# A change to a kernel

A Trainium2 kernel in raw Bass for eight cores. Each change is traced through the code before it is run; then its result is given, and at the end why.

## The inputs

From the reference program:

~~~python
D_MODEL = 1024
BATCH = 8
SEQ = 2048
DEPTH = 2
DEC_BATCH = 128
DEC_SEQ = 1
PAST_LEN = 16384
PAGE_SIZE = 128
D_MIX = D_MODEL
W_A = D_MIX // 2
W_B = D_MIX - W_A
POOL_WINDOWS = (2, 4, 8, 16)
N_POOL_GROUPS = len(POOL_WINDOWS)
POOL_GROUP_DIM = W_A // N_POOL_GROUPS
POOL_BUF = max(POOL_WINDOWS) - 1
CHUNK = 128
N_HEADS_B = 4
HEAD_DIM_B = W_B // N_HEADS_B
D_IN = 2 * W_A + 3 * W_B
EPS = 1e-6
kernel_name = "hymba_pool_chunkmlp_step"
def setup_inputs(seed: int = 0) -> dict:
    key = jax.random.key(seed)
    ks = jax.random.split(key, 12)
    nrm = jax.random.normal
    return {
        "x_prompt": nrm(ks[0], (BATCH, SEQ, D_MODEL), jnp.float32),
        "x_sample": nrm(ks[1], (DEC_BATCH, DEC_SEQ, D_MODEL), jnp.float32),
        "state_pool": nrm(ks[2], (DEPTH, DEC_BATCH, POOL_BUF, W_A), jnp.float32),
        "norm_g": 1.0 + 0.1 * nrm(ks[3], (DEPTH, D_MODEL), jnp.float32),
        "w_in": nrm(ks[4], (DEPTH, D_MODEL, D_IN), jnp.float32) * D_MODEL ** -0.5,
        "w_pool": nrm(ks[5], (DEPTH, N_POOL_GROUPS, POOL_GROUP_DIM, POOL_GROUP_DIM), jnp.float32) * POOL_GROUP_DIM ** -0.5,
        "pool_scale": 1.0 + 0.1 * nrm(ks[6], (DEPTH, W_A), jnp.float32),
        "v_norm_g": 1.0 + 0.1 * nrm(ks[7], (DEPTH, W_B), jnp.float32),
        "w_s": nrm(ks[8], (DEPTH, N_HEADS_B, CHUNK, CHUNK), jnp.float32) * CHUNK ** -0.5,
        "b_s": 1.0 + 0.1 * nrm(ks[9], (DEPTH, N_HEADS_B, CHUNK), jnp.float32),
        "w_out": nrm(ks[10], (DEPTH, D_MIX, D_MODEL), jnp.float32) * D_MIX ** -0.5,
        "final_norm_g": 1.0 + 0.1 * nrm(ks[11], (D_MODEL,), jnp.float32),
    }
~~~

## The kernel

This version passes the check below. Parts that the changes do not touch are left out, as marked.

~~~python
import numpy as np
from contextlib import ExitStack
import concourse.bass as bass
import concourse.mybir as mybir
from concourse.bass_utils import run_bass_kernel_spmd
F32 = mybir.dt.float32
BF16 = mybir.dt.bfloat16
AF = mybir.ActivationFunctionType
ALU = mybir.AluOpType
AX = mybir.AxisListType
PE, ACT, DVE, POOL, SP = "tensor", "scalar", "vector", "gpsimd", "sync"
ENGS = (PE, ACT, DVE, POOL, SP)
NCORES = 8
D = 1024
SEQ = 2048
WA = 512
WB = 512
DIN = 2560
NS = 16
PB = 15
EPS = 1e-6
RD = D ** -0.5
RV = 128 ** -0.5
TPG = 4
GT = TPG * 128
NG = SEQ // GT
NSLOT = 8
NT = SEQ // 128
NHB = 3
HALO = 16
AW = HALO + GT
NCPK = 16 + 8 + 64
C_AIN, C_AGATE, C_U, C_V, C_BGATE = 0, 512, 1024, 1536, 2048
WINDOWS = (2, 4, 8, 16)
def _flat(xs):
    out = []
    for x in xs:
        if isinstance(x, (list, tuple)):
            out.extend(_flat(x))
        else:
            out.append(x)
    return out
class Buf:
    __slots__ = ("name", "writer", "readers")
    def __init__(self, name):
        self.name = name
        self.writer = None
        self.readers = []
class Op:
    __slots__ = ("eng", "fn", "deps", "dma", "tok", "used", "group")
    def __init__(self, eng, fn, dma=None, group=False):
        self.eng = eng
        self.fn = fn
        self.deps = []
        self.dma = dma
        self.group = group
        self.tok = None
        self.used = False
class Sched:
    def __init__(self):
        self.ops = {e: [] for e in ENGS}
        self.all = []
    def emit(self, eng, fn, reads=(), writes=(), deps=(), dma=None, group=False):
        op = Op(eng, fn, dma, group)
        reads = _flat(reads)
        writes = _flat(writes)
        dd = []
        for b in reads:
            if b.writer is not None:
                dd.append(b.writer)
        for b in writes:
            dd.extend(b.readers)
            if b.writer is not None:
                dd.append(b.writer)
        dd.extend(d for d in deps if d is not None)
        seen = set()
        for d in dd:
            if d is op or id(d) in seen:
                continue
            if d.eng == PE and eng == PE and d.dma is None:
                continue
            seen.add(id(d))
            d.used = True
            op.deps.append(d)
        for b in reads:
            b.readers.append(op)
        for b in writes:
            b.writer = op
            b.readers = []
        self.ops[eng].append(op)
        self.all.append(op)
        return op
    def resolve(self):
        keys = {}
        dma_cnt = {}
        group_ops = {}
        for e in ENGS:
            cnt = 0
            for op in self.ops[e]:
                if op.dma is not None:
                    dma_cnt[op.dma] = dma_cnt.get(op.dma, 0) + 16
                    op.tok = (op.dma, dma_cnt[op.dma])
                    keys[op.dma] = None
                    if op.group:
                        group_ops.setdefault(op.dma, []).append(op)
                elif op.used:
                    cnt += 1
                    op.tok = (e, cnt)
                    keys[e] = None
        for k, ops in group_ops.items():
            for op in ops:
                op.tok = (k, dma_cnt[k])
        return keys
    def run_engine(self, e, h, sems):
        waited = {}
        for op in self.ops[e]:
            for d in op.deps:
                key, val = d.tok
                if waited.get(key, 0) < val:
                    h.wait_ge(sems[key], val)
                    waited[key] = val
            ins = op.fn(h)
            if op.dma is not None:
                ins.then_inc(sems[op.dma], 16)
            elif op.used:
                ins.then_inc(sems[e], 1)
class Banks:
    def __init__(self, tensors, tag):
        self.t = tensors
        self.bufs = [Buf(f"{tag}{i}") for i in range(len(tensors))]
        self.nxt = 0
    def alloc(self):
        i = self.nxt
        self.nxt = (self.nxt + 1) % len(self.t)
        return self.t[i], self.bufs[i]
def build_program():
    nc = bass.Bass("TRN2", target_bir_lowering=False)
    S = Sched()
    def din(name, shape):
        return nc.dram_tensor(name, list(shape), F32, kind="ExternalInput").ap()
    def dout(name, shape):
        return nc.dram_tensor(name, list(shape), F32, kind="ExternalOutput").ap()
    x_d = din("x", [SEQ, D])
    xs_d = din("xs", [NS, D])
    st_d = din("st", [2, NS, PB, WA])
    win_d = din("win_h", [2, 5, 128, 4096])
    wpool_d = din("wpool_h", [2, 128, 512])
    psc_d = din("pool_scale", [2, WA])
    vng_d = din("vng_h", [2, 128, WB])
    bsr_d = din("bsr_h", [128, 258])
# ... lines 151 to 158 left out
    ys_d = dout("ys", [NS, D])
    pp_d = dout("pp", [2, PB, WA])
    pso_d = dout("pso", [2, NS, PB, WA])
    cvp_d = dout("cvp", [2, 128, WB])
    cvs_d = dout("cvs", [2, NS, WB])
    with ExitStack() as es:
        def sb(name, shape, dt):
            return es.enter_context(nc.sbuf_tensor(name, list(shape), dt))
        def ps(name, shape, dt):
            return es.enter_context(nc.psum_tensor(name, list(shape), dt))
# ... lines 169 to 200 left out
        hTs = sb("hTs", [128, 8, NS], BF16)
        wb = sb("wb", [NS, 16], F32)
        ws00 = wb[:, 0:8].rearrange("p (l g o) -> p l g o", l=2, g=4)
        bs0 = wb[:, 8:16].rearrange("p (l g o) -> p l g o", l=2, g=4)
        smp = sb("smp", [128, D], F32)
        smpb = sb("smpb", [128, D], BF16)
        Q = [slice(32 * q, 32 * q + NS) for q in range(4)]
        xs_sb = smp[Q[0], :]
        ssum = smp[Q[1], :]
        ains = smp[Q[2], 0:512]
        sga_s = smp[Q[2], 512:1024]
        s_s = smp[Q[3], 0:512]
        sgb_s = smp[Q[3], 512:1024]
        vns = vnf[Q[0], :]
        tmp_s = vnf[Q[1], :]
        psc_bc = vnf[Q[2], :]
        sq_s = vnf[Q[3], :]
        hbs = smpb[Q[1], :]
        mixs = smpb[Q[2], :]
        ds_s = smpb[Q[3], 0:512]
# ... lines 221 to 236 left out
        bankT = Banks(pT, "pT")
        bankF = Banks(pF, "pF")
        B = {}
        ALIAS = {
# ... lines 241 to 246 left out
        def buf(name):
            if name in ALIAS:
                return [buf(n) for n in ALIAS[name]]
            if name not in B:
                B[name] = Buf(name)
            return B[name]
        ctr = {"c": 0, "c4": 0, "ok": 0, "dk": 0}
        def nxt_ctr(k):
            v = ctr[k]
            ctr[k] += 1
            return v
        def _okey():
            return f"out{nxt_ctr('ok')}"
        def ldma(out_ap, in_ap, wbuf, deps=(), eng=SP):
            return S.emit(eng, lambda h, o=out_ap, i=in_ap: h.dma_start(out=o, in_=i), writes=[wbuf],
                          dma=f"c{nxt_ctr('dk')}", deps=deps)
        def load_tile(t, deps=(), eng=SP):
            slot = t % NSLOT
            r0 = t * 128
            return S.emit(eng, lambda h, s=slot, r=r0: h.dma_start(out=xg[:, s, :], in_=x_d[r:r + 128, :]),
                          writes=[buf(f"x{slot}")], dma=f"xl{slot}" if eng == SP else f"xp{slot}", deps=deps)
        def bc(row, n=128):
            return row.broadcast_to([n, row.shape[1]])
        stage_ops = []
        WIN_ORDER = (C_V, C_AIN, C_AGATE, C_BGATE, C_U)
        PIECES = {(0, C_V): 4, (0, C_AIN): 2}
        wop = {}
        def wdma(out_ap, in_ap, wb, key, deps=()):
            wop[key] = S.emit(POOL, lambda h, o=out_ap, i=in_ap: h.dma_start(out=o, in_=i), writes=[wb], dma=key, deps=deps)
        def load_win(l, cb):
            src = win_d[l, cb // 512].rearrange("p (k e) -> p k e", k=8)
            n = PIECES.get((l, cb), 1)
            for j in range(n):
                ks = slice(j * 8 // n, (j + 1) * 8 // n)
                wdma(win[l][:, cb // 512, ks, :], src[:, ks, :], wbufs(l, cb, ks.start, ks.stop), f"w{l}_{cb}_{j}")
        def wbufs(l, cb, k0=0, k1=8):
            return [buf(f"win{l}_{cb}_{q}") for q in range(k0 // 2, k1 // 2)]
        def load_wpool(l):
            wdma(wpool[:, l, :, :], wpool_d[l].rearrange("c (g d) -> c g d", g=4), buf(f"wpool{l}"), f"wpool{l}")
        def load_wout(l, halves=(0, 1), deps=()):
            for hf in halves:
                wdma(wout[l][:, hf, :, :], wout_d[l, hf].rearrange("p (k e) -> p k e", k=8),
                     buf(f"wout{l}_{hf}"), f"wout{l}_{hf}", deps)
        def stage(*a, **k):
            stage_ops.append(ldma(*a, **k))
# ... lines 292 to 307 left out
        load_tile(4, eng=POOL)
        load_tile(5, eng=POOL)
        load_wout(0, (1,))
        load_tile(6, eng=POOL)
        load_tile(7, eng=POOL)
# ... lines 313 to 331 left out
        def prep_ws(l):
            stage_ops.append(S.emit(DVE, lambda h: h.tensor_tensor(
                out=wsT[:, l, :, :], in0=wsf[l], in1=mask.unsqueeze(1).broadcast_to([128, 4, 128]), op=ALU.mult),
                reads=[buf(f"wsf{l}"), buf("mask")], writes=[buf(f"wsT{l}")]))
        def prep_bias():
            bb = buf("bsf")
            S.emit(DVE, lambda h: h.tensor_copy(out=bhi, in_=bsf), reads=[bb], writes=[buf("bhi")])
            S.emit(DVE, lambda h: h.tensor_copy(out=bhif, in_=bhi), reads=[buf("bhi")], writes=[buf("bhif")])
            S.emit(DVE, lambda h: h.tensor_tensor(out=bsf, in0=bsf, in1=bhif, op=ALU.subtract),
                   reads=[bb, buf("bhif")], writes=[bb])
            S.emit(DVE, lambda h: h.tensor_copy(out=blo, in_=bsf), reads=[bb], writes=[buf("blo")])
            S.emit(DVE, lambda h: h.tensor_scalar(out=bhif, in0=bhi, scalar1=m01[:, 0:1], scalar2=None, op0=ALU.mult),
                   reads=[buf("bhi"), bb, buf("blo")], writes=[buf("bhif")])
            S.emit(DVE, lambda h: h.scalar_tensor_tensor(out=bias2[:, :, :].rearrange("p l i -> p (l i)"), in0=blo,
                                                         scalar=m01[:, 1:2], in1=bhif, op0=ALU.mult, op1=ALU.add),
                   reads=[buf("blo"), buf("bhif"), bb], writes=[buf("bias2")])
        def state_sum(l, g):
            q = slice(32 * g, 32 * g + 32)
            stage_ops.append(S.emit(DVE, lambda h: h.tensor_reduce(
                out=red[q, l, :], in_=st_sb[l][q, 16 - WINDOWS[g]:PB, :].rearrange("p r j -> p j r"), axis=AX.X, op=ALU.add),
                reads=[buf(f"st_sb{l}")], writes=[buf(f"red{l}{g}")]))
        def state_move():
            sv = ssum.rearrange("p (l c) -> p l c", l=2)
            for c in range(8):
                stage_ops.append(S.emit(SP, lambda h, c=c: h.dma_start(out=sv[:, :, 64 * c:64 * c + 64],
                                                                       in_=red[16 * c:16 * c + 16, :, :]),
                                        reads=[buf(f"red{l}{c // 2}") for l in range(2)], writes=[buf(f"ssum_{c}")],
                                        dma=f"c{nxt_ctr('dk')}"))
        def xslot(G, i):
            return (G * TPG + i) % NSLOT
        def xbuf(G, i):
            return buf(f"x{xslot(G, i)}")
        def xap(G, i):
            return xg[:, xslot(G, i), :]
        def rstd_ops(src_ap, src_bufs, n_feat, nparts=128, no_pool=False):
            c = nxt_ctr("c")
            cb_ = buf(f"ssx_{c}")
            S.emit(ACT, lambda h: h.activation(out=junk[0:nparts, 0:n_feat], in_=src_ap, func=AF.Square, scale=RD,
                                               accum_out=ssx[0:nparts, c:c + 1]),
                   reads=list(src_bufs) + [buf("ssx")], writes=[cb_, buf("vscr")])
            rb = buf(f"rsx_{c}")
            if no_pool:
                S.emit(ACT, lambda h: h.activation(out=rsx[0:nparts, c:c + 1], in_=ssx[0:nparts, c:c + 1], func=AF.Sqrt,
                                                   bias=epsb[0:nparts, 0:1]),
                       reads=[cb_, buf("epsb")], writes=[rb])
                S.emit(DVE, lambda h: h.reciprocal(out=rsx[0:nparts, c:c + 1], in_=rsx[0:nparts, c:c + 1]),
                       reads=[rb], writes=[rb])
                return c, rb
            rstd_from(c, cb_, rb, nparts)
            return c, rb
        def rstd_from(c, cb_, rb, nparts=128):
            pool_rsqrt(rsx[0:nparts, c:c + 1], ssx[0:nparts, c:c + 1], nhalf[0:nparts, 0:1], [cb_], [rb])
        def pool_rsqrt(out, ms, expo, rd, wr):
            S.emit(POOL, lambda h: h.tensor_scalar(out=out, in0=ms, scalar1=EPS, scalar2=None, op0=ALU.add), reads=rd, writes=wr)
            S.emit(POOL, lambda h: h.tensor_tensor(out=out, in0=out, in1=expo, op=ALU.pow), reads=wr + [buf("nhalf")],
                   writes=wr)
        def idle_mm(n, dep=None):
            def f(h):
                r = None
                for _ in range(n):
                    r = h.matmul(out=pF[5][:, :], lhsT=mix[:, 0, 0:128], rhs=mix[:, 0, :], start=True, stop=True)
                return r
            S.emit(PE, f, reads=[buf("mix0")], writes=[bankF.bufs[5]], deps=[dep])
        def norm_first(i):
            xa = xap(0, i)
            sq = len(S.all)
            c, rb = rstd_ops(xa, [xbuf(0, i)], D, no_pool=True)
            if i < 2:
                S.emit(DVE, lambda h: h.tensor_scalar(out=hb[:, i % NHB, :], in0=xa, scalar1=rsx[:, c:c + 1], scalar2=None,
                                                      op0=ALU.mult),
                       reads=[xbuf(0, i), rb], writes=[buf(f"hb{i % NHB}")])
            else:
                S.emit(ACT, lambda h: h.activation(out=hb[:, i % NHB, :], in_=xa, func=AF.Copy, scale=rsx[:, c:c + 1]),
                       reads=[xbuf(0, i), rb], writes=[buf(f"hb{i % NHB}")])
            return S.all[sq]
        class Norm:
            def __init__(self, G):
                self.G = G
                self.c0 = ctr["c"]
                ctr["c"] += TPG
            def square(self, i):
                xa = xap(self.G, i)
                c = self.c0 + i
                S.emit(ACT, lambda h: h.activation(out=junk[:, 0:D], in_=xa, func=AF.Square, scale=RD, accum_out=ssx[:, c:c + 1]),
                       reads=[xbuf(self.G, i), buf("ssx")], writes=[buf(f"ssx_{c}"), buf("vscr")])
            def rstd(self, i0=0, n=TPG):
                c = self.c0 + i0
                cs = [buf(f"ssx_{c + j}") for j in range(n)]
                rs = [buf(f"rsx_{c + j}") for j in range(n)]
                pool_rsqrt(rsx[:, c:c + n], ssx[:, c:c + n], nhalf[:, 0:n], cs, rs)
            def scale(self, i):
                xa = xap(self.G, i)
                c = self.c0 + i
                S.emit(ACT, lambda h: h.activation(out=hb[:, i % NHB, :], in_=xa, func=AF.Copy, scale=rsx[:, c:c + 1]),
                       reads=[xbuf(self.G, i), buf(f"rsx_{c}")], writes=[buf(f"hb{i % NHB}")])
        def norm_tr(G, l, i):
            j = i % NHB
            pt, ptb = bankT.alloc()
            def f_tr(h):
                r = None
                for k in range(8):
                    r = h.transpose(out=pt[:, k * 128:(k + 1) * 128], in_=hb[:, j, k * 128:(k + 1) * 128],
                                    identity=ident[:, :])
                return r
            S.emit(PE, f_tr, reads=[buf(f"hb{j}"), buf("ident")], writes=[ptb])
            S.emit(DVE, lambda h: h.tensor_tensor(out=hT[:, :, i * 128:(i + 1) * 128],
                                                  in0=pt[:, :].rearrange("p (k t) -> p k t", k=8),
                                                  in1=gT[:, l, :].unsqueeze(2).broadcast_to([128, 8, 128]), op=ALU.mult),
                   reads=[ptb, buf(f"gT{l}")], writes=[buf(f"hT{i}")])
        def norm_dt(i):
            j = i % NHB
            S.emit(ACT, lambda h: h.dma_start_transpose(out=hT[:, :, i * 128:(i + 1) * 128], in_=hb[:, j, :]),
                   reads=[buf(f"hb{j}")], writes=[buf(f"hT{i}")], dma=f"tr{i}")
        def norm_g(l, i0, n=1):
            hbufs = [buf(f"hT{i}") for i in range(i0, i0 + n)]
            def f(h):
                r = None
                for k in range(8):
                    c = slice(i0 * 128, (i0 + n) * 128)
                    r = h.tensor_scalar(out=hT[:, k, c], in0=hT[:, k, c], scalar1=gT[:, l, k:k + 1], scalar2=None, op0=ALU.mult)
                return r
            S.emit(DVE, f, reads=hbufs + [buf(f"gT{l}")], writes=hbufs)
        HALVES = ((0, 4), (4, 8))
        def proj(l, cb, out_ap, pfb, lhsT, rhs, hbufs, parts=HALVES):
            for k0, k1 in parts:
                def f(h, k0=k0, k1=k1):
                    r = None
                    for k in range(k0, k1):
                        r = h.matmul(out=out_ap, lhsT=lhsT(k), rhs=rhs(k), start=(k == 0), stop=(k == 7))
                    return r
                S.emit(PE, f, reads=hbufs + wbufs(l, cb, k0, k1), writes=[pfb])
        def proj_fm(l, col0, bank=None, parts=HALVES):
            cb = (col0 // 512) * 512
            pf, pfb = bank or bankF.alloc()
            proj(l, cb, pf[:, 0:GT], pfb, lambda k: win[l][:, cb // 512, k, col0 - cb:col0 - cb + 128], lambda k: hT[:, k, :],
                 [buf(f"hT{i}") for i in range(TPG)], parts)
            return pf, pfb
        def proj_tm(l, i, col0, bank=None, parts=HALVES):
            pf, pfb = bank or bankF.alloc()
            proj(l, col0, pf[:, :], pfb, lambda k: hT[:, k, i * 128:(i + 1) * 128],
                 lambda k: win[l][:, col0 // 512, k, :], [buf(f"hT{i}")], parts)
            return pf, pfb
        def colmm(l, lhsT, jobs, reads):
            pf, pfb = bankF.alloc()
            def f(h):
                r = None
                for k in range(8):
                    for q, rhs in enumerate(jobs):
                        w = rhs(k)
                        r = h.matmul(out=pf[Q[q], 0:w.shape[-1]], lhsT=lhsT(k), rhs=w, start=(k == 0), stop=(k == 7))
                return r
            S.emit(PE, f, reads=reads, writes=[pfb])
            return pf, pfb
        def pooling(G, l, g):
            w = WINDOWS[g]
            sl = g % 2
            ab = buf(f"a_sb{sl}")
            ahb = buf(f"a_halo{sl}")
            a = a_sb[:, sl, :]
            PENG = DVE if g >= 2 else POOL
            S.emit(PENG, lambda h: h.tensor_copy(out=a_sb[:, sl, 0:HALO], in_=halo[:, l, g, :]),
                   reads=[buf(f"halo{l}_{g}")], writes=[ahb])
            if g == 0:
                S.emit(POOL, lambda h: h.tensor_tensor(out=d_sb[:, 0, :], in0=a_sb[:, sl, HALO - 1:AW - 1],
                                                       in1=a_sb[:, sl, HALO:AW], op=ALU.subtract),
                       reads=[ab, ahb], writes=[buf("d0")])
                S.emit(POOL, lambda h: h.tensor_copy(out=halo[:, l, g, :], in_=a_sb[:, sl, GT:AW]),
                       reads=[ab], writes=[buf(f"halo{l}_{g}")])
                if G == 0:
                    S.emit(POOL, lambda h: h.memset(d_sb[:, 0, 0:1], 0.0), writes=[buf("d0")])
                return
            T0, T1 = (Tp if g == 1 else Tt)[:, 0, :], (Tp if g == 1 else Tt)[:, 1, :]
            tb = [buf("Tp0"), buf("Tp1")] if g == 1 else [buf("T0"), buf("T1")]
            src, srcb = a, [ab, ahb]
            shift = 1
            c_from = HALO - (w - 1) + 1
            for s_ in range(g + 1):
                dst = (T0, T1)[s_ % 2]
                dstb = tb[s_ % 2]
                S.emit(PENG, lambda h, dst=dst, src=src, c0=c_from, sh=shift: h.tensor_tensor(
                    out=dst[:, c0:AW], in0=src[:, c0:AW], in1=src[:, c0 - sh:AW - sh], op=ALU.add),
                    reads=srcb, writes=[dstb])
                src, srcb = dst, [dstb]
# ... lines 515 to 519 left out
            S.emit(DVE, lambda h, src=src: h.scalar_tensor_tensor(
                out=d_sb[:, g, :], in0=src[:, HALO:AW], scalar=1.0 / w, in1=a_sb[:, sl, HALO:AW],
                op0=ALU.mult, op1=ALU.subtract),
                reads=srcb + [ab], writes=[buf(f"d{g}")])
            if G == 0:
                S.emit(DVE, lambda h, src=src: h.tensor_tensor(out=fix_t[:, :], in0=src[:, HALO:HALO + 16],
                                                               in1=invcnt[:, g, :], op=ALU.mult),
                       reads=srcb + [buf("invcnt")], writes=[buf("fix_t")])
                S.emit(DVE, lambda h: h.tensor_tensor(out=d_sb[:, g, 0:16], in0=fix_t[:, :], in1=a_sb[:, sl, HALO:HALO + 16],
                                                      op=ALU.subtract),
                       reads=[buf("fix_t"), ab], writes=[buf(f"d{g}")])
        def v_stats(l, pf, pfb, sq, sqb, nparts=128):
            S.emit(ACT, lambda h: h.activation(out=sq, in_=pf[0:nparts, :], func=AF.Square, scale=RV), reads=[pfb], writes=[sqb])
            c = nxt_ctr("c4")
            sb_ = buf(f"ss4_{c}")
            S.emit(DVE, lambda h: h.tensor_reduce(out=ss4[0:nparts, c, :], in_=sq.rearrange("p (h d) -> p h d", h=4),
                                                  axis=AX.X, op=ALU.add),
                   reads=[sqb, buf("ss4")], writes=[sb_])
            rb = buf(f"rs4_{c}")
            pool_rsqrt(rs4[0:nparts, c, :], ss4[0:nparts, c, :], nhalf[0:nparts, :], [sb_], [rb])
            return c, rb
        def v_scale(l, pf, pfb, c, rb, out, outb, nparts=128):
            def f(h):
                r = None
                for hh in range(4):
                    s = slice(hh * 128, (hh + 1) * 128)
                    r = h.scalar_tensor_tensor(out=out[:, s], in0=pf[0:nparts, s], scalar=rs4[0:nparts, c, hh:hh + 1],
                                               in1=vg_bc[0:nparts, l, s], op0=ALU.mult, op1=ALU.mult)
                return r
            S.emit(DVE, f, reads=[pfb, rb, buf(f"vg_bc{l}")], writes=[outb])
        def v_tile(G, l, i, pf, pfb):
            c, rb = v_stats(l, pf, pfb, vscr[:, :], buf("vscr"))
            def stage2():
                if not (G == NG - 1 and i == TPG - 1):
                    v_scale(l, pf, pfb, c, rb, vn_sb[:, i, :], buf(f"vn{i}"))
                else:
                    v_scale(l, pf, pfb, c, rb, vnf[:, :], buf("vnf"))
                    S.emit(DVE, lambda h: h.tensor_copy(out=vn_sb[:, i, :], in_=vnf[:, :]), reads=[buf("vnf")],
                           writes=[buf(f"vn{i}")])
                    S.emit(SP, lambda h: h.dma_start(out=cvp_d[l], in_=vnf[:, :]), reads=[buf("vnf")], dma=_okey())
            return stage2
        xsb = buf("xs")
        smp_st = {}
        def transpose_s(src, srcb, q, nk, dst, dstb, l=None):
            pt, ptb = bankT.alloc()
            def f(h):
                r = None
                for k in range(nk):
                    r = h.transpose(out=pt[:, k * NS:(k + 1) * NS], in_=src[:, k * 128:(k + 1) * 128],
                                    identity=ident[Q[q], 32 * q:32 * q + NS])
                return r
            S.emit(PE, f, reads=[srcb, buf("ident")], writes=[ptb])
            pv = pt[:, 0:nk * NS].rearrange("p (k t) -> p k t", k=nk)
            if l is None:
                S.emit(DVE, lambda h: h.tensor_copy(out=dst, in_=pv), reads=[ptb], writes=[dstb])
            else:
                S.emit(DVE, lambda h: h.tensor_tensor(out=dst, in0=pv, in1=gT[:, l, :].unsqueeze(2).broadcast_to([128, 8, NS]),
                                                      op=ALU.mult), reads=[ptb, buf(f"gT{l}")], writes=[dstb])
        def s_square(l):
            c = nxt_ctr("c")
            smp_st[l] = c
            S.emit(ACT, lambda h: h.activation(out=junk[0:NS, 0:D], in_=xs_sb, func=AF.Square, scale=RD, accum_out=ssx[0:NS, c:c + 1]),
                   reads=[xsb, buf("ssx")], writes=[buf(f"ssx_{c}"), buf("vscr")])
        def s_rstd(l):
            c = smp_st[l]
            rstd_from(c, buf(f"ssx_{c}"), buf(f"rsx_{c}"), NS)
        def s_scale(l):
            c = smp_st[l]
            S.emit(ACT, lambda h: h.activation(out=hbs, in_=xs_sb, func=AF.Copy, scale=rsx[0:NS, c:c + 1]),
                   reads=[xsb, buf(f"rsx_{c}")], writes=[buf("hbs")])
            S.emit(SP, lambda h: h.dma_start(out=psc_bc, in_=bc(psc_d[l:l + 1, :], NS)), writes=[buf("psc_bc")],
                   dma=f"pscbc{l}")
        def s_tr(l):
            transpose_s(hbs, buf("hbs"), 1, 8, hTs[:, :, :], buf("hTs"), l)
        S_BLOCKS = (C_V, C_AGATE, C_AIN, C_BGATE)
        def s_proj(l):
            smp_st[l, "p"] = colmm(l, lambda k: hTs[:, k, :],
                                   [lambda k, c=c: win[l][:, c // 512, k, :] for c in S_BLOCKS],
                                   [buf("hTs")] + [b for c in S_BLOCKS for b in wbufs(l, c)])
        def s_a(l):
            pa, pab = smp_st[l, "p"]
            S.emit(ACT, lambda h: h.copy(out=ains, in_=pa[Q[2], :]), reads=[pab], writes=[buf("ains")])
            S.emit(SP, lambda h: h.dma_start(out=pso_d[l][:, PB - 1, :], in_=ains), reads=[buf("ains")], dma=_okey())
            for g in range(4):
                w = WINDOWS[g]
                s = slice(g * 128, (g + 1) * 128)
                S.emit(DVE, lambda h, s=s, w=w: h.tensor_scalar(out=tmp_s[:, s], in0=ains[:, s], scalar1=(1.0 / w - 1.0),
                                                                scalar2=None, op0=ALU.mult),
                       reads=[buf("ains")], writes=[buf("tmp_s")])
            for g in range(4):
                w = WINDOWS[g]
                s = slice(g * 128, (g + 1) * 128)
                S.emit(DVE, lambda h, s=s, w=w, g=g: h.scalar_tensor_tensor(
                    out=ds_s[:, s], in0=ssum[:, l * 512 + g * 128:l * 512 + (g + 1) * 128], scalar=1.0 / w,
                    in1=tmp_s[:, s], op0=ALU.mult, op1=ALU.add),
                    reads=[buf(f"ssum_{c}") for c in range(8)] + [buf("tmp_s")], writes=[buf("ds_s")])
        def s_v(l):
            pv, pvb = smp_st[l, "p"]
            c, rb = v_stats(l, pv, pvb, sq_s, buf("sq_s"), NS)
            v_scale(l, pv, pvb, c, rb, vns, buf("vns"), NS)
            S.emit(SP, lambda h: h.dma_start(out=cvs_d[l], in_=vns), reads=[buf("vns")], dma=_okey())
            def f_s(h):
                r = None
                for hh in range(4):
                    s = slice(hh * 128, (hh + 1) * 128)
                    r = h.tensor_scalar(out=s_s[:, s], in0=vns[:, s], scalar1=ws00[:, l, hh, :], scalar2=bs0[:, l, hh, :],
                                        op0=ALU.mult, op1=ALU.add)
                return r
            S.emit(DVE, f_s, reads=[buf("vns"), buf("ws00"), buf("bs0")], writes=[buf("s_s")])
        def s_gate(l, ab):
            dst, db = ((sga_s, buf("sga_s")), (sgb_s, buf("sgb_s")))[ab]
            pg, pgb = smp_st[l, "p"]
            S.emit(ACT, lambda h: h.activation(out=dst, in_=pg[Q[(1, 3)[ab]], :], func=AF.Silu), reads=[pgb], writes=[db])
        def s_u(l):
            pu, pub = colmm(l, lambda k: hTs[:, k, :],
                            [lambda k, q=q: win[l][:, C_U // 512, k, 128 * q:128 * q + 128] for q in range(4)],
                            [buf("hTs")] + wbufs(l, C_U))
            def f_u(h):
                r = None
                for q in range(4):
                    s = slice(128 * q, 128 * q + 128)
                    r = h.tensor_tensor(out=sgb_s[:, s], in0=pu[Q[q], 0:128], in1=sgb_s[:, s], op=ALU.mult)
                return r
            S.emit(DVE, f_u, reads=[pub, buf("sgb_s")], writes=[buf("sgb_s")])
            S.emit(DVE, lambda h: h.tensor_tensor(out=mixs[:, WA:D], in0=sgb_s, in1=s_s, op=ALU.mult),
                   reads=[buf("sgb_s"), buf("s_s")], writes=[buf("mixs")])
            transpose_s(ds_s, buf("ds_s"), 3, 4, dsT[:, :, :], buf("dsT"))
        def s_pool(l):
            pP, pPb = bankF.alloc()
            def f_pl(h):
                r = None
                for g in range(4):
                    r = h.matmul(out=pP[0:NS, g * 128:(g + 1) * 128], lhsT=dsT[:, g, :], rhs=wpool[:, l, g, :],
                                 start=True, stop=True)
                return r
            S.emit(PE, f_pl, reads=[buf("dsT"), buf(f"wpool{l}")], writes=[pPb])
            S.emit(DVE, lambda h: h.tensor_tensor(out=psc_bc, in0=pP[0:NS, :], in1=psc_bc, op=ALU.mult),
                   reads=[pPb, buf("psc_bc")], writes=[buf("psc_bc")])
            S.emit(DVE, lambda h: h.tensor_tensor(out=mixs[:, 0:WA], in0=psc_bc, in1=sga_s, op=ALU.mult),
                   reads=[buf("psc_bc"), buf("sga_s")], writes=[buf("mixs")])
        def s_mix(l):
            transpose_s(mixs, buf("mixs"), 2, 8, mixTs[:, :, :], buf("mixTs"))
        def s_out(l):
            pf, pfb = colmm(l, lambda k: mixTs[:, k, :],
                            [lambda k, q=q: wout[l][:, q // 2, k, 256 * (q % 2):256 * (q % 2) + 256] for q in range(4)],
                            [buf("mixTs"), buf(f"wout{l}_0"), buf(f"wout{l}_1")])
            def f_o(h):
                r = None
                for q in range(4):
                    s = slice(256 * q, 256 * q + 256)
                    r = h.tensor_tensor(out=xs_sb[:, s], in0=pf[Q[q], 0:256], in1=xs_sb[:, s], op=ALU.add)
                return r
            S.emit(DVE, f_o, reads=[pfb, xsb], writes=[xsb])
        def s_final():
            c, rb = rstd_ops(xs_sb, [xsb], D, nparts=NS)
            S.emit(DVE, lambda h: h.scalar_tensor_tensor(out=xs_sb, in0=xs_sb, scalar=rsx[0:NS, c:c + 1],
                                                         in1=g_bc[0:NS, :], op0=ALU.mult, op1=ALU.mult),
                   reads=[xsb, rb, buf("g_bc2")], writes=[xsb])
            S.emit(SP, lambda h: h.dma_start(out=ys_d[:, :], in_=xs_sb), reads=[xsb], dma=_okey())
        class Finals(Norm):
            def __init__(self, G):
                super().__init__(G)
                self.c1 = ctr["c"]
                ctr["c"] += TPG
            def store(self, i, load_next=None):
                c = self.c0 + i
                xa = xap(self.G, i)
                S.emit(DVE, lambda h: h.scalar_tensor_tensor(out=xa, in0=xa, scalar=rsx[:, c:c + 1], in1=g_bc[:, :],
                                                             op0=ALU.mult, op1=ALU.mult),
                       reads=[xbuf(self.G, i), buf(f"rsx_{c}"), buf("g_bc2")], writes=[xbuf(self.G, i)])
                t = self.G * TPG + i
# ... lines 691 to 696 left out
            def square_half(self, i, hf):
                xa = xap(self.G, i)[:, hf * 512:(hf + 1) * 512]
                c = self.c0 + i if hf else self.c1 + i
                S.emit(ACT, lambda h: h.activation(out=junk[:, 0:512], in_=xa, func=AF.Square, scale=RD,
                                                   accum_out=ssx[:, c:c + 1]),
                       reads=[xbuf(self.G, i), buf("ssx")], writes=[buf(f"ssx_{c}"), buf("vscr")])
            def mean_half(self, i):
                c = self.c1 + i
                S.emit(DVE, lambda h: h.tensor_scalar(out=rsx[:, c:c + 1], in0=ssx[:, c:c + 1], scalar1=EPS,
                                                      scalar2=None, op0=ALU.add),
                       reads=[buf(f"ssx_{c}")], writes=[buf(f"rsx_{c}")])
            def rstd_halves(self, i):
                c, c1 = self.c0 + i, self.c1 + i
                S.emit(ACT, lambda h: h.activation(out=rsx[:, c:c + 1], in_=ssx[:, c:c + 1], func=AF.Sqrt,
                                                   bias=rsx[:, c1:c1 + 1]),
                       reads=[buf(f"ssx_{c}"), buf(f"rsx_{c1}")], writes=[buf(f"rsx_{c}")])
                S.emit(DVE, lambda h: h.reciprocal(out=rsx[:, c:c + 1], in_=rsx[:, c:c + 1]),
                       reads=[buf(f"rsx_{c}")], writes=[buf(f"rsx_{c}")])
            def times_g(self, i, hf):
                slot = xslot(self.G, i)
                s = slice(hf * 512, hf * 512 + 512)
                S.emit(DVE, lambda h: h.tensor_tensor(out=yt[:, i % 2, s], in0=xg[:, slot, s], in1=g_bc[:, s], op=ALU.mult),
                       reads=[xbuf(self.G, i), buf("g_bc2")], writes=[buf(f"yt{i % 2}{hf}")])
            def store_halves(self, i):
                c = self.c0 + i
                t = self.G * TPG + i
                for hf in range(2):
                    s = slice(hf * 512, hf * 512 + 512)
                    yb = buf(f"yt{i % 2}{hf}")
                    rd = [yb, buf(f"rsx_{c}")]
                    if hf:
                        S.emit(DVE, lambda h, s=s: h.tensor_scalar(out=yt[:, i % 2, s], in0=yt[:, i % 2, s],
                                                                   scalar1=rsx[:, c:c + 1], scalar2=None, op0=ALU.mult),
                               reads=rd, writes=[yb])
                    else:
                        S.emit(ACT, lambda h, s=s: h.activation(out=yt[:, i % 2, s], in_=yt[:, i % 2, s], func=AF.Copy,
                                                                scale=rsx[:, c:c + 1]), reads=rd, writes=[yb])
                    S.emit((ACT, SP)[hf], lambda h, s=s: h.dma_start(out=y_d[t * 128:t * 128 + 128, s], in_=yt[:, i % 2, s]),
                           reads=[yb], dma=_okey())
        items = []
        for p in range(NG // 2):
            for l in range(2):
                items += [(2 * p, l), (2 * p + 1, l)]
        def hooks_of(n):
            hk = {}
            if n in (1, 3):
                l = n // 2
                hk["a"] = [lambda: s_square(l)]
                hk["ag"] = [lambda: s_rstd(l)]
                hk["bg"] = [lambda: s_scale(l)]
                hk["o1"] = [lambda: s_tr(l)]
            if n in (2, 4):
                l = n // 2 - 1
                hk["ag"] = [lambda: s_proj(l), lambda: s_a(l), lambda: s_v(l), lambda: s_gate(l, 0), lambda: s_gate(l, 1)]
                hk["bg"] = [lambda: s_u(l)]
                if l == 0:
                    hk["v"] = [lambda: load_wout(1, deps=stage_ops)]
                hk["h3"] = [lambda: s_pool(l)]
                hk["o0"] = [lambda: s_mix(l)]
                hk["o2"] = [lambda: s_out(l)]
            if n == 5:
                hk["v"] = [s_final]
            if n == 0:
                hk["pre"] = [prep_bias]
                hk["bg"] = [lambda: prep_ws(0), load_second]
            if n == 1:
                hk["h0"] = [lambda: prep_ws(1)]
                for j in range(4):
                    hk.setdefault(f"h{j}", []).append(lambda j=j: state_sum(0, 3 - j))
                    hk.setdefault(f"o{j}", []).append(lambda j=j: state_sum(1, 3 - j))
                hk["o3"] += [state_move, prep_end]
            return hk
        def load_second():
            for cb in WIN_ORDER:
                load_win(1, cb)
            load_wpool(1)
        def prep_end():
            ldma(g_bc[:, :], bc(fng_d[0:1, :]), buf("g_bc2"))
            for l in range(2):
                S.emit(SP, lambda h, l=l: h.dma_start(out=pso_d[l][:, 0:PB - 1, :], in_=st_d[l][:, 1:PB, :]), dma=_okey())
        finals = {}
        def run_item(n):
            G, l = items[n]
            nx = items[n + 1] if n + 1 < len(items) else None
            lastG = (G == NG - 1)
            hooks = hooks_of(n)
            prev = finals.get(items[n - 1][0]) if n and items[n - 1][1] == 1 else None
            fin = finals.setdefault(G, Finals(G)) if l == 1 else None
            nrm = Norm(nx[0]) if nx is not None else None
            def at(place):
                for f in hooks.get(place, ()):
                    f()
# ... lines 789 to 804 left out
            if n > 0:
                banks = [None] * TPG
            else:
                for k0 in (2, 4):
                    for i in range(TPG):
# ... lines 810 to 812 left out
            for i in range(TPG):
                pf, pfb = proj_tm(l, i, C_V, banks[i], last)
                st2 = v_tile(G, l, i, pf, pfb)
                if pend is not None:
                    pend()
                elif prev is not None:
                    prev.store(TPG - 1, (TPG - 2, TPG - 1))
                pend = st2
            pend()
# ... lines 822 to 833 left out
            for g in range(4):
                pf, pfb = proj_fm(l, C_AGATE + g * 128)
                S.emit(ACT, lambda h, pf=pf, g=g: h.activation(out=mix[:, g, :], in_=pf[:, 0:GT], func=AF.Silu),
                       reads=[pfb], writes=[buf(f"mix{g}")])
                if nrm is not None and n > 0:
                    nrm.square(g)
            if nrm is not None and n > 0:
                nrm.rstd()
            if lastG:
                pf, pfb = colmm(l, lambda k: hT[:, k, GT - NS:GT],
                                [lambda k, q=q: win[l][:, C_AIN // 512, k, 128 * q:128 * q + 128] for q in range(4)],
                                [buf(f"hT{TPG - 1}")] + wbufs(l, C_AIN))
                S.emit(ACT, lambda h, pf=pf: h.copy(out=vnf[:, 0:128], in_=pf[:, 0:128]), reads=[pfb], writes=[buf("vnf")])
                for q in range(4):
                    S.emit(SP, lambda h, q=q: h.dma_start(out=pp_d[l][:, 128 * q:128 * q + 128],
                                                          in_=vnf[32 * q + NS - PB:32 * q + NS, 0:128]),
                           reads=[buf("vnf")], dma=_okey())
            at("ag")
            def pool_mm(g):
                pf, pfb = bankF.alloc()
                S.emit(PE, lambda h: h.matmul(out=pf[:, 0:GT], lhsT=wpool[:, l, g, :], rhs=d_sb[:, g, :],
                                              start=True, stop=True),
                       reads=[buf(f"d{g}"), buf(f"wpool{l}")], writes=[pfb])
                S.emit(DVE, lambda h: h.scalar_tensor_tensor(
                    out=mix[:, g, :], in0=pf[:, 0:GT], scalar=psc[:, l, g, :], in1=mix[:, g, :],
                    op0=ALU.mult, op1=ALU.mult),
                    reads=[pfb, buf(f"psc{l}"), buf(f"mix{g}")], writes=[buf(f"mix{g}")])
            for hh in range(4):
# ... lines 862 to 869 left out
            def u_mm(hh):
                pf, pfb = proj_fm(l, C_U + hh * 128)
                S.emit(DVE, lambda h: h.tensor_tensor(out=mix[:, 4 + hh, :], in0=pf[:, 0:GT], in1=mix[:, 4 + hh, :],
                                                      op=ALU.mult),
                       reads=[pfb, buf(f"mix{4 + hh}")], writes=[buf(f"mix{4 + hh}")])
            def bias_mm(banks):
                def f(h):
                    r = None
                    for hh in range(4):
                        q = slice(32 * hh, 32 * hh + 2)
                        r = h.matmul(out=banks[hh][0][:, 0:GT].rearrange("p (c i) -> p c i", c=TPG), lhsT=ones[q, :],
                                     rhs=bias2[q, l, :].unsqueeze(1).broadcast_to([2, TPG, 128]), start=True, stop=False)
                    return r
                S.emit(PE, f, reads=[buf("bias2"), buf("ones")], writes=[b for _, b in banks])
            def chunk_mm(hh, pf, pfb):
                def f(h):
                    r = None
                    for c in range(TPG):
                        r = h.matmul(out=pf[:, c * 128:(c + 1) * 128], lhsT=vn_sb[:, c, hh * 128:(hh + 1) * 128],
                                     rhs=wsT[:, l, hh, :], start=False, stop=(c == TPG - 1))
                    return r
                S.emit(PE, f, reads=[buf(f"vn{c}") for c in range(TPG)] + [buf(f"wsT{l}")], writes=[pfb])
                S.emit(DVE, lambda h: h.tensor_tensor(out=mix[:, 4 + hh, :], in0=pf[:, 0:GT], in1=mix[:, 4 + hh, :],
                                                      op=ALU.mult),
                       reads=[pfb, buf(f"mix{4 + hh}")], writes=[buf(f"mix{4 + hh}")])
# ... lines 895 to 906 left out
            def out_mm(i, hf):
                pf, pfb = bankF.alloc()
                for hk in range(2):
                    def f(h, hk=hk):
                        r = None
                        for k in range(4 * hk, 4 * hk + 4):
                            r = h.matmul(out=pf[:, :], lhsT=mix[:, k, i * 128:(i + 1) * 128],
                                         rhs=wout[l][:, hf, k, :], start=(k == 0), stop=(k == 7))
                        return r
# ... lines 916 to 977 left out
        sems = {k: es.enter_context(nc.semaphore(f"s_{k}")) for k in keys}
        with nc.allow_non_contiguous_dma(reason="small strided parameter / state loads"), nc.Block() as block:
            @block.sync
            def _(h):
                run_sync(S, h, sems)
            @block.tensor
            def _(h):
                S.run_engine(PE, h, sems)
            @block.scalar
            def _(h):
                S.run_engine(ACT, h, sems)
            @block.vector
            def _(h):
                S.run_engine(DVE, h, sems)
            @block.gpsimd
            def _(h):
                S.run_engine(POOL, h, sems)
# ... lines 995 to 997 left out
    ops = S.ops[SP]
# ... lines 999 to 1009 left out
_NC_CACHE = {}
def _consts():
    inv = np.zeros((4, 16), dtype=np.float32)
    for g, w in enumerate(WINDOWS):
        for t in range(16):
            inv[g, t] = 1.0 / min(t + 1, w)
    m01 = np.zeros((4, 32, 2), dtype=np.float32)
    m01[:, 0, 0] = m01[:, 1, 1] = 1.0
    ident = np.eye(128, dtype=np.float32)
    mask = np.triu(np.ones((128, 128), dtype=np.float32))
    return ident, np.broadcast_to(inv.reshape(1, 64), (128, 64)), m01, mask
def kernel(x_prompt, x_sample, state_pool, norm_g, w_in, w_pool, pool_scale, v_norm_g, w_s, b_s, w_out,
# ... lines 1022 to 1058 left out
    R = res.results
# ... lines 1060 to 1068 left out
~~~

## The check

Each version is built for the chip and then run in the instruction-level simulator with its race detector on. The run must end, and the outputs must be finite and agree with the reference within bounds. A version can fail by a data race, a semaphore race, a deadlock, NaN or inf, wrong values, a read of memory that it has not written, or a refusal by the build. The simulator fills memory that was never written with NaN and refuses most reads of bytes that still belong to an earlier tile. The race detector takes semaphore waits and drains, with what follows from them, as order. Queue order serves between TensorE's matmuls and transposes, except in the row-tile case below; on another engine it does not order a compute instruction's write after an earlier compute instruction's read, whatever the distance. It also counts as data races, when nothing orders them, two engines on one PSUM bank and 32-partition quadrant, reads included; two matmuls from different row tiles of one tiling mode into one bank and quadrant; and two Pool instructions in which different Q7 cores both read or both write the same 16 partitions, the cores being counted from each operand's start partition. A wait on an engine's compute instruction covers its earlier compute instructions. Most reads of SBUF or PSUM bytes last written under another tensor's name are refused, padding included.

## Change 1, to the kernel above

~~~diff
--- before.py
+++ after.py
@@ -60,8 +60,16 @@
     def __init__(self):
         self.ops = {e: [] for e in ENGS}
         self.all = []
-    def emit(self, eng, fn, reads=(), writes=(), deps=(), dma=None, group=False):
+        self.part = None
+    def emit(self, eng, fn, reads=(), writes=(), deps=(), dma=None, group=False, part=False):
         op = Op(eng, fn, dma, group)
+        if eng == POOL and dma is None:
+            prev = [o for o in self.ops[POOL][-40:] if o.dma is None][-1:]
+            if part:
+                deps = list(deps) + prev
+            elif self.part is not None:
+                deps = list(deps) + [self.part]
+            self.part = op if part else None
         reads = _flat(reads)
         writes = _flat(writes)
         dd = []
@@ -471,8 +479,12 @@
             proj(l, col0, pf[:, :], pfb, lambda k: hT[:, k, i * 128:(i + 1) * 128],
                  lambda k: win[l][:, col0 // 512, k, :], [buf(f"hT{i}")], parts)
             return pf, pfb
-        def colmm(l, lhsT, jobs, reads):
-            pf, pfb = bankF.alloc()
+        def colmm(l, lhsT, jobs, reads, tbank=False):
+            if tbank:
+                pt, pfb = bankT.alloc()
+                pf = pt[:, :].bitcast(F32)
+            else:
+                pf, pfb = bankF.alloc()
             def f(h):
                 r = None
                 for k in range(8):
@@ -595,28 +607,27 @@
         def s_proj(l):
             smp_st[l, "p"] = colmm(l, lambda k: hTs[:, k, :],
                                    [lambda k, c=c: win[l][:, c // 512, k, :] for c in S_BLOCKS],
-                                   [buf("hTs")] + [b for c in S_BLOCKS for b in wbufs(l, c)])
+                                   [buf("hTs")] + [b for c in S_BLOCKS for b in wbufs(l, c)], tbank=True)
         def s_a(l):
             pa, pab = smp_st[l, "p"]
             S.emit(ACT, lambda h: h.copy(out=ains, in_=pa[Q[2], :]), reads=[pab], writes=[buf("ains")])
             S.emit(SP, lambda h: h.dma_start(out=pso_d[l][:, PB - 1, :], in_=ains), reads=[buf("ains")], dma=_okey())
-            for g in range(4):
-                w = WINDOWS[g]
-                s = slice(g * 128, (g + 1) * 128)
-                S.emit(DVE, lambda h, s=s, w=w: h.tensor_scalar(out=tmp_s[:, s], in0=ains[:, s], scalar1=(1.0 / w - 1.0),
-                                                                scalar2=None, op0=ALU.mult),
-                       reads=[buf("ains")], writes=[buf("tmp_s")])
-            for g in range(4):
-                w = WINDOWS[g]
-                s = slice(g * 128, (g + 1) * 128)
-                S.emit(DVE, lambda h, s=s, w=w, g=g: h.scalar_tensor_tensor(
-                    out=ds_s[:, s], in0=ssum[:, l * 512 + g * 128:l * 512 + (g + 1) * 128], scalar=1.0 / w,
-                    in1=tmp_s[:, s], op0=ALU.mult, op1=ALU.add),
-                    reads=[buf(f"ssum_{c}") for c in range(8)] + [buf("tmp_s")], writes=[buf("ds_s")])
+            sv = ssum[:, l * 512:(l + 1) * 512]
+            ssb = [buf(f"ssum_{c}") for c in range(8)]
+            for out, in_, f_w, rd, wr in ((sv, sv, lambda w: 1.0 / w, ssb, [buf(f"ssum{l}")]),
+                                          (tmp_s, ains, lambda w: 1.0 / w - 1.0, [buf("ains")], [buf("tmp_s")])):
+                for g, w in enumerate(WINDOWS):
+                    s = slice(g * 128, (g + 1) * 128)
+                    S.emit(POOL, lambda h, s=s, w=w, out=out, in_=in_, f_w=f_w: h.tensor_scalar(
+                        out=out[:, s], in0=in_[:, s], scalar1=f_w(w), scalar2=None, op0=ALU.mult), reads=rd, writes=wr, part=True)
+            S.emit(POOL, lambda h: h.tensor_tensor(out=ds_s, in0=sv, in1=tmp_s, op=ALU.add),
+                   reads=[buf(f"ssum{l}"), buf("tmp_s")], writes=[buf("ds_s")], part=True)
         def s_v(l):
             pv, pvb = smp_st[l, "p"]
-            c, rb = v_stats(l, pv, pvb, sq_s, buf("sq_s"), NS)
-            v_scale(l, pv, pvb, c, rb, vns, buf("vns"), NS)
+            smp_st[l, "v"] = v_stats(l, pv, pvb, sq_s, buf("sq_s"), NS)
+        def s_v2(l):
+            pv, pvb = smp_st[l, "p"]
+            v_scale(l, pv, pvb, *smp_st[l, "v"], vns, buf("vns"), NS)
             S.emit(SP, lambda h: h.dma_start(out=cvs_d[l], in_=vns), reads=[buf("vns")], dma=_okey())
             def f_s(h):
                 r = None
@@ -625,15 +636,17 @@
                     r = h.tensor_scalar(out=s_s[:, s], in0=vns[:, s], scalar1=ws00[:, l, hh, :], scalar2=bs0[:, l, hh, :],
                                         op0=ALU.mult, op1=ALU.add)
                 return r
-            S.emit(DVE, f_s, reads=[buf("vns"), buf("ws00"), buf("bs0")], writes=[buf("s_s")])
+            S.emit(POOL, f_s, reads=[buf("vns"), buf("ws00"), buf("bs0")], writes=[buf("s_s")], part=True)
         def s_gate(l, ab):
             dst, db = ((sga_s, buf("sga_s")), (sgb_s, buf("sgb_s")))[ab]
             pg, pgb = smp_st[l, "p"]
             S.emit(ACT, lambda h: h.activation(out=dst, in_=pg[Q[(1, 3)[ab]], :], func=AF.Silu), reads=[pgb], writes=[db])
         def s_u(l):
-            pu, pub = colmm(l, lambda k: hTs[:, k, :],
+            smp_st[l, "u"] = colmm(l, lambda k: hTs[:, k, :],
                             [lambda k, q=q: win[l][:, C_U // 512, k, 128 * q:128 * q + 128] for q in range(4)],
-                            [buf("hTs")] + wbufs(l, C_U))
+                            [buf("hTs")] + wbufs(l, C_U), tbank=True)
+        def s_u2(l):
+            pu, pub = smp_st[l, "u"]
             def f_u(h):
                 r = None
                 for q in range(4):
@@ -641,8 +654,9 @@
                     r = h.tensor_tensor(out=sgb_s[:, s], in0=pu[Q[q], 0:128], in1=sgb_s[:, s], op=ALU.mult)
                 return r
             S.emit(DVE, f_u, reads=[pub, buf("sgb_s")], writes=[buf("sgb_s")])
-            S.emit(DVE, lambda h: h.tensor_tensor(out=mixs[:, WA:D], in0=sgb_s, in1=s_s, op=ALU.mult),
-                   reads=[buf("sgb_s"), buf("s_s")], writes=[buf("mixs")])
+            S.emit(POOL, lambda h: h.tensor_tensor(out=mixs[:, WA:D], in0=sgb_s, in1=s_s, op=ALU.mult),
+                   reads=[buf("sgb_s"), buf("s_s")], writes=[buf("mixs")], part=True)
+        def s_tr_ds():
             transpose_s(ds_s, buf("ds_s"), 3, 4, dsT[:, :, :], buf("dsT"))
         def s_pool(l):
             pP, pPb = bankF.alloc()
@@ -655,8 +669,8 @@
             S.emit(PE, f_pl, reads=[buf("dsT"), buf(f"wpool{l}")], writes=[pPb])
             S.emit(DVE, lambda h: h.tensor_tensor(out=psc_bc, in0=pP[0:NS, :], in1=psc_bc, op=ALU.mult),
                    reads=[pPb, buf("psc_bc")], writes=[buf("psc_bc")])
-            S.emit(DVE, lambda h: h.tensor_tensor(out=mixs[:, 0:WA], in0=psc_bc, in1=sga_s, op=ALU.mult),
-                   reads=[buf("psc_bc"), buf("sga_s")], writes=[buf("mixs")])
+            S.emit(POOL, lambda h: h.tensor_tensor(out=mixs[:, 0:WA], in0=psc_bc, in1=sga_s, op=ALU.mult),
+                   reads=[buf("psc_bc"), buf("sga_s")], writes=[buf("mixs")], part=True)
         def s_mix(l):
             transpose_s(mixs, buf("mixs"), 2, 8, mixTs[:, :, :], buf("mixTs"))
         def s_out(l):
@@ -747,8 +761,10 @@
                 hk["o1"] = [lambda: s_tr(l)]
             if n in (2, 4):
                 l = n // 2 - 1
-                hk["ag"] = [lambda: s_proj(l), lambda: s_a(l), lambda: s_v(l), lambda: s_gate(l, 0), lambda: s_gate(l, 1)]
-                hk["bg"] = [lambda: s_u(l)]
+                hk["ag"] = [lambda: s_proj(l), lambda: s_a(l), lambda: s_gate(l, 0), lambda: s_gate(l, 1)]
+                hk["bg"] = [lambda: s_u(l), lambda: s_v(l)]
+                hk["h1"] = [lambda: s_v2(l)]
+                hk["h2"] = [lambda: s_u2(l), s_tr_ds]
                 if l == 0:
                     hk["v"] = [lambda: load_wout(1, deps=stage_ops)]
                 hk["h3"] = [lambda: s_pool(l)]
~~~

### Trace

1. The diff, hunk by hunk.
- `emit`: new flag `part`. A Pool op with `part=True` depends on the previous non-DMA Pool op, and the next plain Pool op depends on the last `part` op. This touches the `gpsimd` semaphore.
- `colmm`: `tbank=True` takes a `bankT` bank, viewed through `bitcast(F32)`.
- `s_proj`: uses `tbank`. `s_a`: eight `tensor_scalar` and one `tensor_tensor` on Pool. `ssum` is scaled in place under a new Buf `ssum{l}`; `tmp_s` and `ds_s` are written.
- `s_v` is split into `s_v` and `s_v2`. `f_s` (four instructions, pointer scalars `ws00`, `bs0`) moves to Pool.
- `s_u` is split into `s_u` (`tbank`), `s_u2` and `s_tr_ds`. The write of `mixs[:, WA:D]` moves to Pool.
- `s_pool`: the write of `mixs[:, 0:WA]` moves to Pool.
- Hooks for n = 2, 4: "ag" proj, a, gates; "bg" u, v; "h1" v2; "h2" u2, tr_ds.

2. The chain in `emit`. `prev` is the last non-DMA op among the last 40 Pool ops. It enters `dd`, is marked `used` and gets `then_inc(sems[e], 1)`. `run_engine` issues `wait_ge` before `op.fn`. Consecutive ops are therefore ordered whenever either is `part`, and every edge points to an earlier-emitted op, so no cycle forms. The waits stand between ops only. Instructions inside one `fn` get none, and only the returned last one increments.

3. The bitcast bank. `norm_tr` writes `pt[:, k*128:(k+1)*128]` for k = 0..7 from bf16 data. That is 1024 columns × 2 bytes = 2048 bytes, or 512 fp32 columns after the cast. `colmm` writes `pf[Q[q], 0:512]` at partitions 0, 32, 64, 96, with fp32 output and `start=(k == 0)` per quadrant. The four groups sit in different quadrants, so no start clears another group's bits. The tensor name is unchanged, and each reader takes the 16 rows just written. The declaration of `pT` is left out, so its size is inferred from these uses.

4. How long does the projection bank stay live? Its readers now run from "ag" to "h1" (`v_scale`). `s_u` takes the next `bankT` slot at "bg", and `s_tr_ds` takes another at "h2", after `s_u2` is emitted. With two banks: proj gets slot a, u gets slot b, `s_tr_ds` gets slot a again, and its PE write waits on `v_scale` through `b.readers`. A `norm_tr` between "bg" and "h1" would overwrite a live bank. The bank count and those call sites are left out, so this stays open.

5. Two engines on one bank and quadrant? Projection bank: ACT reads quadrant 2 (`ains`), 1 and 3 (gates) and 0 (Square). DVE reads quadrant 0 only, in `v_scale`. It waits on `rb`, which follows `tensor_reduce`, which follows the Square through `sqb`. The u bank is read by DVE alone, after the PE write of `pub`. Both close.

6. `s_a` on Pool, l = 0. Trips g = 0..3 scale `ssum[:, 0:128]` to `[:, 384:512]` by 1/2, 1/4, 1/8, 1/16, with reads of `ssum_0..7` waiting on the `state_move` DMAs. For l = 1 the columns are 512..1023, disjoint from the first pass. The next four trips write `tmp_s` (start partition 32) from `ains` (start 64) after the ACT copy. The sum is `ssum/w + ains*(1/w - 1)`, as before. Each is its own `part` op, chained by step 2. The final add reads `sv` and `tmp_s`, both starting at 32, and waits on `ssum{l}` and `tmp_s`. For l = 1 its write of `ds_s` waits on the layer-0 transpose as reader. All operands are SBUF.

7. Core counting at the edges of the chain. A `part` op on `sv` has core 0 on partitions 32..47, since cores count from the operand's start. A full-height op such as `pool_rsqrt` or the pooling adds uses core 2 there. The op before is covered by `prev`. The op after is covered by `self.part`, and later ones follow that wait on the same queue. The `pool_rsqrt` of `s_v` uses rows 0..15 from start 0, where core 0 matches the full-height ops.

8. `f_s` on Pool, one op, four instructions hh = 0..3 with no wait between them. Each reads `vns` (`vnf[Q[0], :]`, start 0), `ws00` and `bs0` (`wb`, start 0), so core 0 reads partitions 0..15 every time. Each writes `s_s` (`smp[Q[3], ...]`, start 96), so core 0 writes partitions 96..111 every time. No two different cores read the same 16 partitions, and none write them. Columns are 0:128 up to 384:512, disjoint, and no instruction reads what another wrote. The warning of the Trainium skill, "GPSIMD Engine Reference", concerns reading partitions that a different core wrote in the preceding instruction, which does not occur here. The increment on hh = 3 covers the earlier three by the check's rule.

9. Legality of Pool operands. `f_s` has its input and both fp32 pointer scalars at partition 0. The `mixs[:, WA:D]` multiply reads `sgb_s` and `s_s`, both at 96. The `mixs[:, 0:WA]` multiply reads `psc_bc` (`vnf[Q[2]]`) and `sga_s` (`smp[Q[2]]`), both at 64. Outputs start at 64, 96 or 32, sometimes apart from the inputs. Whether the build accepts such a shift on Pool, the Trainium skill does not say. The check's wording counts cores per operand start, which allows for it without proving it.

10. Moved reads and first writers. `s_s` is written at "h1" and read at "h2". `sgb_s` is written by the gate at "ag", multiplied by `f_u` at "h2", then read on Pool through its Buf. `ds_s` is ready from "ag". `psc_bc` is loaded in `s_scale` of the preceding item. `mixs` gets its right half at "h2" and left half at "h3", and `s_mix` at "o0" waits on the last writer, which waited on the first. This assumes "h1", "h2", "h3" fire in order in lines left out.

11. `vnf` and `hTs` sharing. `vns`, `tmp_s`, `psc_bc` and `sq_s` live in `vnf`, which the prompt path writes only when G == 3, items 5 and 7. All sample work ends in item 4, and the alias table is left out. `s_u` still reads `hTs` at "bg"; the next DVE write of `hTs` waits on that PE read.

12. Removed waits. DVE no longer waits on `ains` or the `ssum_c` DMAs. The only readers of `ssum` are now Pool ops with those waits. `f_u` keeps its waits on `pub` and `sgb_s`.

13. Weighing. No printed line gives a certain fault. The possible ones: a build refusal of Pool operands at differing start partitions or of the bitcast output (steps 3, 9), wrong values from an unseen `bankT` reuse (step 4), and a core-count race. The riskiest new accesses are the partial-height Pool ops beside full-height ones, closed by `deps = list(deps) + prev` and `deps = list(deps) + [self.part]`. The forecast is that this version passes.

Verdict before the run: it passes the check (chance of passing: 66 in 100).

### Result

The version passed the check. It also gave the right result on a Trainium2 chip.

## Why change 1 passed

A near version failed with a data race:

~~~text
RaceCondition: Serialization hazard (Pool instruction with Q7 core 2 reading SBUF partitions 32-47 then Pool instruction with Q7 core 0 reading SBUF partitions 32-47): the earlier instruction is Pool instruction #96 and engine Pool is only synchronized with Pool instructions through #95 when the current instruction issues; two Q7 cores both reading, or both writing, the same 16 SBUF partitions at the same time can corrupt data and hang the Pool engine (seen on trn2 hardware). Make the Pool engine wait for the earlier instruction's completion before it issues the current one.
Earlier instruction:
[cut]
~~~

From that version to this one (the hunks that bear on the fault; 3 others are left out):

~~~diff
--- before.py
+++ after.py
@@ -61,6 +61,14 @@
         self.ops = {e: [] for e in ENGS}
         self.all = []
-    def emit(self, eng, fn, reads=(), writes=(), deps=(), dma=None, group=False):
+        self.part = None
+    def emit(self, eng, fn, reads=(), writes=(), deps=(), dma=None, group=False, part=False):
         op = Op(eng, fn, dma, group)
+        if eng == POOL and dma is None:
+            prev = [o for o in self.ops[POOL][-40:] if o.dma is None][-1:]
+            if part:
+                deps = list(deps) + prev
+            elif self.part is not None:
+                deps = list(deps) + [self.part]
+            self.part = op if part else None
         reads = _flat(reads)
         writes = _flat(writes)
@@ -612,7 +620,7 @@
                     s = slice(g * 128, (g + 1) * 128)
                     S.emit(POOL, lambda h, s=s, w=w, out=out, in_=in_, f_w=f_w: h.tensor_scalar(
-                        out=out[:, s], in0=in_[:, s], scalar1=f_w(w), scalar2=None, op0=ALU.mult), reads=rd, writes=wr)
+                        out=out[:, s], in0=in_[:, s], scalar1=f_w(w), scalar2=None, op0=ALU.mult), reads=rd, writes=wr, part=True)
             S.emit(POOL, lambda h: h.tensor_tensor(out=ds_s, in0=sv, in1=tmp_s, op=ALU.add),
-                   reads=[buf(f"ssum{l}"), buf("tmp_s")], writes=[buf("ds_s")])
+                   reads=[buf(f"ssum{l}"), buf("tmp_s")], writes=[buf("ds_s")], part=True)
         def s_v(l):
             pv, pvb = smp_st[l, "p"]
~~~

The easiest place to break was the meeting of 16-row Pool instructions with full-height ones. The rule comes from the check and the message: two Q7 cores may not both read, or both write, the same 16 partitions unordered, cores counted from each operand's start partition. `ssum = smp[Q[1], :]` starts at partition 32, so the first scaling in `s_a` has core 0 reading partitions 32-47. A full-height Pool instruction reads them with core 2 (32 / 16). That matches the near version's message: #96 with core 2, then core 0, synchronized only through #95. The pair is likely a full-height op such as `pool_rsqrt`, followed by that scaling. They share no `Buf`, so `emit` drew no edge.

In the passing version the scaling carries `part=True`, so `deps = list(deps) + prev` makes it wait on the completion of the preceding Pool op. `deps = list(deps) + [self.part]` guards the next full-height op. Before the change the scaling and adding in `s_a` ran on DVE.

The Trainium skill, "GPSIMD Engine Reference", says consecutive Pool instructions are no barrier, but it warns only of read-after-write. The message adds read-with-read. The passing version was right on a chip; no chip run of the near version is shown.

The trace in hindsight. Step 7 decided it: it placed core 0 of the `sv` op and core 2 of a full-height op on partitions 32..47, the pair of cores in the message, and closed it with `prev` and `self.part` from step 2. One sentence of step 11 is false: sample work does not end in item 4, since `hk["v"] = [s_final]` runs `s_final` in item 5. `s_final` names `xs_sb` in `smp` and no view of `vnf`, so the step's point about `vnf` is not upset by it. Steps 3, 4, 10 and 11 rested on left-out lines: the `pT` declaration, the bank count, the hook order and the alias table; the two-bank run in step 4 was a guess. The result settles the open doubts: the build accepts the `bitcast(F32)` output and these Pool outputs that start apart from their inputs, and no `bankT` reuse spoiled the outputs.

To carry over. When ops on a partial partition range that starts above 0 move to Pool, count the Q7 cores from each operand's start partition for the op and for the Pool ops before and after it that nothing orders against it. Where different cores both read or both write the same 16 partitions, look for a completion wait, since tracking by buffer draws no edge between unrelated tensors.
